# Rescheduling the adaLN modulation accumulation: two chunk groups share the MLP loop, and the layer-0 modulation products move later

A Trainium2 kernel in raw Bass, reviewed for correctness before it was run.

## The reference

~~~python
import jax, jax.numpy as jnp
from jax import lax
import numpy as np
D_MODEL = 1024
BATCH = 1
SEQ = 256
DEPTH = 2
CHUNK = 64
N_MIXERS = 2
GLA_HEADS = 4
GLA_DK = D_MODEL // 2
GLA_DV = D_MODEL
GLA_DK_HEAD = GLA_DK // GLA_HEADS
GLA_DV_HEAD = GLA_DV // GLA_HEADS
GLA_GATE_RANK = 16
GLA_GATE_TAU = 16.0
GLA_IN_WIDTH = 2 * GLA_DK + 2 * GLA_DV + GLA_GATE_RANK
ATT_HEADS = 16
ATT_HEAD_DIM = D_MODEL // ATT_HEADS
LEFT_CHUNKS = 8
BAND = (LEFT_CHUNKS + 1) * CHUNK
MAX_REL = 128
N_REL = 2 * MAX_REL + 1
D_FF = 4 * D_MODEL
DEEPNORM_ALPHA = (2.0 * DEPTH) ** 0.25
DEEPNORM_BETA = (8.0 * DEPTH) ** -0.25
LN_EPS = 1e-5
RMS_EPS = 1e-6
NEG_INF = -1e30
N_GLA_LAYERS = (DEPTH + 1) // 2
N_ATT_LAYERS = DEPTH // 2
def layer_norm(x, g, b):
    xf = x.astype(jnp.float32)
    mu = jnp.mean(xf, -1, keepdims=True)
    var = jnp.mean(jnp.square(xf - mu), -1, keepdims=True)
    return ((xf - mu) * lax.rsqrt(var + LN_EPS)).astype(x.dtype) * g + b
def gla_mixer(u, w_in, w_gk2, b_gk, g_norm, w_out):
    B_, S_, _ = u.shape
    nC = S_ // CHUNK
    proj = u @ w_in
    q, k, v, g, gk_lr = jnp.split(
        proj, [GLA_DK, 2 * GLA_DK, 2 * GLA_DK + GLA_DV, 2 * GLA_DK + 2 * GLA_DV], axis=-1)
    log_a = jax.nn.log_sigmoid((gk_lr @ w_gk2 + b_gk).astype(jnp.float32)) / GLA_GATE_TAU
    def to_chunks(t, hd):
        return t.reshape(B_, nC, CHUNK, GLA_HEADS, hd).transpose(0, 3, 1, 2, 4)
    qc = to_chunks(q.astype(jnp.float32), GLA_DK_HEAD) * (GLA_DK_HEAD ** -0.5)
    kc = to_chunks(k.astype(jnp.float32), GLA_DK_HEAD)
    vc = to_chunks(v.astype(jnp.float32), GLA_DV_HEAD)
    cum = jnp.cumsum(to_chunks(log_a, GLA_DK_HEAD), axis=3)
    e_pos = jnp.exp(cum)
    e_neg = jnp.exp(-cum)
    q_fwd = qc * e_pos
    a_fwd = jnp.einsum('bhntd,bhnsd->bhnts', q_fwd, kc * e_neg)
    a_bwd = jnp.einsum('bhntd,bhnsd->bhnts', qc * e_neg, kc * e_pos)
    lower = jnp.tril(jnp.ones((CHUNK, CHUNK), dtype=bool))
    o_intra = jnp.einsum('bhnts,bhnsv->bhntv', jnp.where(lower, a_fwd, a_bwd), vc)
    k_to_end = kc * jnp.exp(cum[:, :, :, -1:, :] - cum)
    chunk_decay = jnp.exp(cum[:, :, :, -1, :])
    def step(state, inp):
        qs, ke, vv, dec = inp
        o = jnp.einsum('bhtk,bhkv->bhtv', qs, state)
        state = state * dec[..., None] + jnp.einsum('bhtk,bhtv->bhkv', ke, vv)
        return state, o
    s0 = jnp.zeros((B_, GLA_HEADS, GLA_DK_HEAD, GLA_DV_HEAD), jnp.float32)
    _, o_inter = lax.scan(step, s0, (jnp.moveaxis(q_fwd, 2, 0), jnp.moveaxis(k_to_end, 2, 0),
                                     jnp.moveaxis(vc, 2, 0), jnp.moveaxis(chunk_decay, 2, 0)))
    o = o_intra + jnp.moveaxis(o_inter, 0, 2)
    o = o * lax.rsqrt(jnp.mean(jnp.square(o), -1, keepdims=True) + RMS_EPS)
    o = o * g_norm.astype(jnp.float32)[None, :, None, None, :]
    o = o.transpose(0, 2, 3, 1, 4).reshape(B_, S_, GLA_DV).astype(u.dtype)
    return (o * jax.nn.silu(g)) @ w_out
def chunk_attention(u, w_in, b_in, rel_bias, w_out):
    B_, S_, _ = u.shape
    nC = S_ // CHUNK
    q, k, v = jnp.split(u @ w_in + b_in, 3, axis=-1)
    def heads(t):
        return t.reshape(B_, S_, ATT_HEADS, ATT_HEAD_DIM).transpose(0, 2, 1, 3)
    pad = LEFT_CHUNKS * CHUNK
    qc = (heads(q) * (ATT_HEAD_DIM ** -0.5)).reshape(B_, ATT_HEADS, nC, CHUNK, ATT_HEAD_DIM)
    kp = jnp.pad(heads(k), ((0, 0), (0, 0), (pad, 0), (0, 0)))
    vp = jnp.pad(heads(v), ((0, 0), (0, 0), (pad, 0), (0, 0)))
    key_valid = jnp.arange(S_ + pad) >= pad
    rel = jnp.clip(pad + jnp.arange(CHUNK)[:, None] - jnp.arange(BAND)[None, :], -MAX_REL, MAX_REL) + MAX_REL
    bias = rel_bias.astype(jnp.float32)[:, rel]
    def one_chunk(inp):
        qi, start = inp
        kb = lax.dynamic_slice_in_dim(kp, start, BAND, axis=2)
        vb = lax.dynamic_slice_in_dim(vp, start, BAND, axis=2)
        mb = lax.dynamic_slice_in_dim(key_valid, start, BAND)
        s = jnp.einsum('bhtd,bhjd->bhtj', qi, kb).astype(jnp.float32) + bias
        p = jax.nn.softmax(jnp.where(mb, s, NEG_INF), axis=-1).astype(vb.dtype)
        return jnp.einsum('bhtj,bhjd->bhtd', p, vb)
    o = lax.map(one_chunk, (jnp.moveaxis(qc, 2, 0), jnp.arange(nC) * CHUNK))
    o = o.transpose(1, 0, 3, 2, 4).reshape(B_, S_, D_MODEL)
    return o @ w_out
def squared_relu_mlp(u, w1, w2):
    return jnp.square(jax.nn.relu(u @ w1)) @ w2
def first_inputs(seed: int = 0) -> dict:
    key = jax.random.key(seed)
    ks = jax.random.split(key, 16)
    nrm = lambda k, shape, s: jax.random.normal(k, shape, jnp.float32) * s
    D = D_MODEL
    return {
        "x": nrm(ks[0], (BATCH, SEQ, D), 1.0),
        "c": nrm(ks[1], (BATCH, D), 1.0),
        "w_ada": nrm(ks[2], (DEPTH, D, 6 * D), 0.1 * D ** -0.5),
        "b_ada": nrm(ks[3], (DEPTH, 6 * D), 0.02),
        "ln_g": 1.0 + nrm(ks[4], (DEPTH, 2, D), 0.02),
        "ln_b": nrm(ks[5], (DEPTH, 2, D), 0.02),
        "gla_w_in": nrm(ks[6], (N_GLA_LAYERS, D, GLA_IN_WIDTH), D ** -0.5),
        "gla_w_gk2": nrm(ks[7], (N_GLA_LAYERS, GLA_GATE_RANK, GLA_DK), GLA_GATE_RANK ** -0.5),
        "gla_b_gk": nrm(ks[8], (N_GLA_LAYERS, GLA_DK), 0.1),
        "gla_g_norm": 1.0 + nrm(ks[9], (N_GLA_LAYERS, GLA_HEADS, GLA_DV_HEAD), 0.02),
        "gla_w_out": nrm(ks[10], (N_GLA_LAYERS, GLA_DV, D), DEEPNORM_BETA * GLA_DV ** -0.5),
        "att_w_in": nrm(ks[11], (N_ATT_LAYERS, D, 3 * D), D ** -0.5),
        "att_b_in": nrm(ks[12], (N_ATT_LAYERS, 3 * D), 0.02),
        "att_rel_bias": nrm(ks[13], (N_ATT_LAYERS, ATT_HEADS, N_REL), 0.2),
        "att_w_out": nrm(ks[14], (N_ATT_LAYERS, D, D), DEEPNORM_BETA * D ** -0.5),
        "ff_w1": nrm(jax.random.fold_in(ks[15], 0), (DEPTH, D, D_FF), D ** -0.5),
        "ff_w2": nrm(jax.random.fold_in(ks[15], 1), (DEPTH, D_FF, D), DEEPNORM_BETA * D_FF ** -0.5),
    }
def first_block(x, c, w_ada, b_ada, ln_g, ln_b, gla_w_in, gla_w_gk2, gla_b_gk, gla_g_norm, gla_w_out,
              att_w_in, att_b_in, att_rel_bias, att_w_out, ff_w1, ff_w2):
    c_act = jax.nn.silu(c)
    for i in range(DEPTH):
        mods = jnp.split(c_act @ w_ada[i] + b_ada[i], 6, axis=-1)
        sh1, sc1, g1, sh2, sc2, g2 = [m[:, None, :] for m in mods]
        u = x * (1.0 + sc1) + sh1
        j = i // N_MIXERS
        if i % N_MIXERS == 0:
            y = gla_mixer(u, gla_w_in[j], gla_w_gk2[j], gla_b_gk[j], gla_g_norm[j], gla_w_out[j])
        else:
            y = chunk_attention(u, att_w_in[j], att_b_in[j], att_rel_bias[j], att_w_out[j])
        x = layer_norm(DEEPNORM_ALPHA * x + (1.0 + g1) * y, ln_g[i, 0], ln_b[i, 0])
        u = x * (1.0 + sc2) + sh2
        y = squared_relu_mlp(u, ff_w1[i], ff_w2[i])
        x = layer_norm(DEEPNORM_ALPHA * x + (1.0 + g2) * y, ln_g[i, 1], ln_b[i, 1])
    return x
DEPTH_2 = 1
POOL_WIDTH = D_MODEL // 2
POOL_GROUPS = 4
POOL_GROUP_DIM = POOL_WIDTH // POOL_GROUPS
POOL_WINDOWS = (2, 4, 8, 16)
N_HEADS = 8
HEAD_DIM = 64
ATTN_WIDTH = N_HEADS * HEAD_DIM
ROT_DIM = HEAD_DIM // 4
ROPE_THETA = 500000.0
IDX_HEADS = 8
IDX_DIM = 64
TOPK_MAX = 256
Q_BLOCK = 128
N_BRANCH = 2
D_FF_2 = 2816
CONV_WIDTH = 3
EPS = 1e-6
IN_SPLITS = (POOL_WIDTH, ATTN_WIDTH, ATTN_WIDTH, ATTN_WIDTH,
             IDX_HEADS * IDX_DIM, IDX_DIM, IDX_HEADS, N_BRANCH * D_MODEL)
D_IN = POOL_WIDTH + 3 * ATTN_WIDTH + IDX_HEADS * IDX_DIM + IDX_DIM + IDX_HEADS + N_BRANCH * D_MODEL
def rmsnorm(x, g):
    xf = x.astype(jnp.float32)
    y = xf * lax.rsqrt(jnp.mean(xf * xf, axis=-1, keepdims=True) + EPS)
    return (y * g.astype(jnp.float32)).astype(x.dtype)
def rope_partial(x, pos):
    half = ROT_DIM // 2
    inv_freq = 1.0 / (ROPE_THETA ** (jnp.arange(half, dtype=jnp.float32) * 2.0 / ROT_DIM))
    ang = pos[:, None] * inv_freq[None, :]
    cos = jnp.cos(ang)[None, :, None, :]
    sin = jnp.sin(ang)[None, :, None, :]
    xr = x[..., :ROT_DIM].astype(jnp.float32)
    x1, x2 = xr[..., :half], xr[..., half:]
    rot = jnp.concatenate([x1 * cos - x2 * sin, x2 * cos + x1 * sin], axis=-1)
    return jnp.concatenate([rot.astype(x.dtype), x[..., ROT_DIM:]], axis=-1)
def multiscale_pool(u):
    B, S, _ = u.shape
    ug = u.astype(jnp.float32).reshape(B, S, POOL_GROUPS, POOL_GROUP_DIM)
    c0 = jnp.concatenate([jnp.zeros((B, 1, POOL_GROUPS, POOL_GROUP_DIM), jnp.float32),
                          jnp.cumsum(ug, axis=1)], axis=1)
    t = jnp.arange(S)
    outs = []
    for g, w in enumerate(POOL_WINDOWS):
        lo = jnp.maximum(t + 1 - w, 0)
        cg = c0[:, :, g]
        sums = cg[:, 1:] - cg[:, lo]
        cnt = jnp.minimum(t + 1, w).astype(jnp.float32)[None, :, None]
        outs.append(sums / cnt - ug[:, :, g])
    return jnp.stack(outs, axis=2).astype(u.dtype)
def indexed_sparse_attention(q, k, v, iq, ik, iw):
    B, S, H, Dh = q.shape
    k_top = min(TOPK_MAX, S // 4)
    nblk = S // Q_BLOCK
    kpos = jnp.arange(S)
    def to_blocks(a):
        return a.reshape((B, nblk, Q_BLOCK) + a.shape[2:]).swapaxes(0, 1)
    t_blocks = kpos.reshape(nblk, Q_BLOCK)
    def block_fn(args):
        qb, iqb, iwb, tb = args
        s = jnp.einsum('bqhd,bkd->bhqk', iqb, ik).astype(jnp.float32) * (IDX_DIM ** -0.5)
        w = iwb.astype(jnp.float32) * (IDX_HEADS ** -0.5)
        score = jnp.einsum('bqh,bhqk->bqk', w, jax.nn.relu(s))
        causal = kpos[None, :] <= tb[:, None]
        score = jnp.where(causal[None], score, -jnp.inf)
        _, idx = lax.top_k(score, k_top)
        valid = idx <= tb[None, :, None]
        kg = jax.vmap(lambda kb, ib: kb[ib])(k, idx)
        vg = jax.vmap(lambda vb, ib: vb[ib])(v, idx)
        sc = jnp.einsum('bqhd,bqkhd->bhqk', qb, kg).astype(jnp.float32) * (Dh ** -0.5)
        sc = jnp.where(valid[:, None], sc, -jnp.inf)
        p = jax.nn.softmax(sc, axis=-1)
        return jnp.einsum('bhqk,bqkhd->bqhd', p.astype(vg.dtype), vg)
    out = lax.map(block_fn, (to_blocks(q), to_blocks(iq), to_blocks(iw), t_blocks))
    return out.swapaxes(0, 1).reshape(B, S, H * Dh)
def hybrid_mixer(xn, w_in, pool_w, pool_scale, w_pool_proj, w_attn_proj, w_out):
    B, S, _ = xn.shape
    proj = xn @ w_in
    cuts = [int(c) for c in np.cumsum(IN_SPLITS)[:-1]]
    u_pool, q, k, v, iq, ik, iw, gates = jnp.split(proj, cuts, axis=-1)
    pos = jnp.arange(S, dtype=jnp.float32)
    pooled = multiscale_pool(u_pool)
    mixed = jnp.einsum('bsgc,gcd->bsgd', pooled, pool_w).reshape(B, S, POOL_WIDTH) * pool_scale
    y_pool = mixed @ w_pool_proj
    q = rope_partial(q.reshape(B, S, N_HEADS, HEAD_DIM), pos)
    k = rope_partial(k.reshape(B, S, N_HEADS, HEAD_DIM), pos)
    v = v.reshape(B, S, N_HEADS, HEAD_DIM)
    iq = rope_partial(iq.reshape(B, S, IDX_HEADS, IDX_DIM), pos)
    ik = rope_partial(ik.reshape(B, S, 1, IDX_DIM), pos)[:, :, 0]
    o = indexed_sparse_attention(q, k, v, iq, ik, iw)
    y_attn = o @ w_attn_proj
    g = jax.nn.sigmoid(gates.astype(jnp.float32)).reshape(B, S, N_BRANCH, D_MODEL)
    merged = (g[:, :, 0] * y_pool.astype(jnp.float32) + g[:, :, 1] * y_attn.astype(jnp.float32)).astype(xn.dtype)
    return merged @ w_out
def conv_ffn(xn, w_up, conv_w, conv_b, w_down):
    h = xn @ w_up
    C = h.shape[-1]
    h = lax.conv_general_dilated(h, conv_w[:, None, :].astype(h.dtype), window_strides=(1,),
                                 padding=[(CONV_WIDTH - 1, 0)],
                                 dimension_numbers=('NWC', 'WIO', 'NWC'),
                                 feature_group_count=C) + conv_b
    a, b = jnp.split(h, 2, axis=-1)
    return (jax.nn.silu(a) * b) @ w_down
def second_inputs(seed: int = 0) -> dict:
    key = jax.random.key(seed)
    ks = jax.random.split(key, 16)
    f32 = jnp.float32
    nrm = lambda k, shape, fan: jax.random.normal(k, shape, f32) * (fan ** -0.5)
    L = DEPTH_2
    return {
        "x": jax.random.normal(ks[0], (BATCH, SEQ, D_MODEL), f32),
        "norm_mix_g": 1.0 + 0.05 * jax.random.normal(ks[1], (L, D_MODEL), f32),
        "w_in": nrm(ks[2], (L, D_MODEL, D_IN), D_MODEL),
        "pool_w": nrm(ks[3], (L, POOL_GROUPS, POOL_GROUP_DIM, POOL_GROUP_DIM), POOL_GROUP_DIM),
        "pool_scale": 1.0 + 0.1 * jax.random.normal(ks[4], (L, POOL_WIDTH), f32),
        "w_pool_proj": nrm(ks[5], (L, POOL_WIDTH, D_MODEL), POOL_WIDTH),
        "w_attn_proj": nrm(ks[6], (L, ATTN_WIDTH, D_MODEL), ATTN_WIDTH),
        "w_out": nrm(ks[7], (L, D_MODEL, D_MODEL), D_MODEL),
        "norm_ffn_g": 1.0 + 0.05 * jax.random.normal(ks[8], (L, D_MODEL), f32),
        "w_up": nrm(ks[9], (L, D_MODEL, 2 * D_FF_2), D_MODEL),
        "conv_w": nrm(ks[10], (L, CONV_WIDTH, 2 * D_FF_2), CONV_WIDTH),
        "conv_b": 0.02 * jax.random.normal(ks[11], (L, 2 * D_FF_2), f32),
        "w_down": nrm(ks[12], (L, D_FF_2, D_MODEL), D_FF_2),
        "norm_final_g": 1.0 + 0.05 * jax.random.normal(ks[13], (D_MODEL,), f32),
    }
def second_block(x, norm_mix_g, w_in, pool_w, pool_scale, w_pool_proj, w_attn_proj, w_out,
              norm_ffn_g, w_up, conv_w, conv_b, w_down, norm_final_g):
    h = x
    for l in range(DEPTH_2):
        h = h + hybrid_mixer(rmsnorm(h, norm_mix_g[l]), w_in[l], pool_w[l], pool_scale[l],
                             w_pool_proj[l], w_attn_proj[l], w_out[l])
        h = h + conv_ffn(rmsnorm(h, norm_ffn_g[l]), w_up[l], conv_w[l], conv_b[l], w_down[l])
    return rmsnorm(h, norm_final_g)
def setup_inputs(seed=0):
    out = dict(first_inputs(seed))
    for name, value in second_inputs(seed + 1).items():
        if name != "x":
            out[name + "_2"] = value
    return out
def reference(
    x, c, w_ada, b_ada, ln_g, ln_b, gla_w_in, gla_w_gk2, gla_b_gk, gla_g_norm, gla_w_out,
    att_w_in, att_b_in, att_rel_bias, att_w_out, ff_w1, ff_w2, norm_mix_g_2, w_in_2, pool_w_2,
    pool_scale_2, w_pool_proj_2, w_attn_proj_2, w_out_2, norm_ffn_g_2, w_up_2, conv_w_2,
    conv_b_2, w_down_2, norm_final_g_2,
):
    x = first_block(
        x, c, w_ada, b_ada, ln_g, ln_b, gla_w_in, gla_w_gk2, gla_b_gk, gla_g_norm, gla_w_out,
        att_w_in, att_b_in, att_rel_bias, att_w_out, ff_w1, ff_w2,
    )
    return second_block(
        x, norm_mix_g_2, w_in_2, pool_w_2, pool_scale_2, w_pool_proj_2, w_attn_proj_2, w_out_2,
        norm_ffn_g_2, w_up_2, conv_w_2, conv_b_2, w_down_2, norm_final_g_2,
    )
_drawn_inputs = setup_inputs
def setup_inputs(seed=0):
    import zlib
    import numpy as np
    out = dict(_drawn_inputs(seed))
    spreads = {}
    factors = {'gla_b_gk': 4.377,
     'gla_g_norm': 6.865,
     'att_b_in': 4.776,
     'att_rel_bias': 4.151,
     'conv_b_2': 4.264}
    for name, (base, spread) in spreads.items():
        noise = np.random.default_rng([zlib.crc32(name.encode()), seed]).standard_normal(out[name].shape)
        drawn = base * np.exp(spread * noise) if base else spread * noise
        out[name] = __import__('jax').numpy.asarray(drawn.astype(out[name].dtype))
    for name, factor in factors.items():
        out[name] = (out[name] * factor).astype(out[name].dtype)
    return out
~~~

## The kernel before

This version passed the check below.

Parts that the change does not touch are left out, as marked.

~~~python
from contextlib import ExitStack
import numpy as np
import concourse.bass as bass
from concourse import mybir
F32 = mybir.dt.float32
F32R = mybir.dt.float32r
I32 = mybir.dt.int32
ACT = mybir.ActivationFunctionType
ALU = mybir.AluOpType
AX = mybir.AxisListType
P = 128
D = 1024
KT = D // P
S = 256
ST = S // P
DEPTH = 2
CHUNK = 64
NCH = S // CHUNK
GLA_H, GLA_DK, GLA_DV, GLA_RANK = 4, 128, 256, 16
ATT_H, HD = 16, 64
MAX_REL = 128
D_FF = 4096
ALPHA = (2.0 * DEPTH) ** 0.25
LN_EPS, RMS_EPS = 1e-5, 1e-6
NEG = -1e30
TAKEN = -3e38
POOL_WINDOWS = (2, 4, 8, 16)
ATT2_H = 8
IDX_H = 8
ROT = 16
ROPE_THETA = 500000.0
TOPK = min(256, S // 4)
D_FF2 = 2816
FT2 = D_FF2 // P
CW = 2048
N_RAW, N_SPLIT, N_ADA_RING = 4, 2, 3
ADA_COLS = 6 * D
ADA_CHUNKS = KT * ADA_COLS // CW
# ... lines 39 to 48 left out
SIZES = chunk_sizes()
VEC_PARTS = [("c", KT), ("b_ada", DEPTH * 48), ("ln_g", 4 * KT), ("ln_b", 4 * KT), ("b_gk", 4),
             ("g_norm", 8), ("att_b", 24), ("pool_scale", 4), ("norm_mix", 8), ("norm_ffn", 8),
             ("conv_b", 2 * FT2), ("conv_w", 3 * 2 * FT2), ("norm_final", 8)]
VEC = {}
# ... lines 54 to 57 left out
N_VEC = _at
class Tok:
    def __init__(self, sem, base, loop=None, step=None):
        self.sem, self.base, self.loop, self.step = sem, base, loop, step
    def value(self, loop, i):
# ... lines 63 to 68 left out
class Lag:
    def __init__(self, tok=None, back=1):
        self.tok, self.back = tok, back
    def bind(self, tok):
        self.tok = tok
    @property
    def sem(self):
        return self.tok.sem
    def value(self, loop, i):
# ... lines 78 to 82 left out
class Queues:
    def __init__(self, nc, sem):
        self.nc, self.sem = nc, sem
        self.items = {k: [] for k in ("pe", "act", "dve", "pool", "sp")}
# ... lines 87 to 113 left out
    def dve(self, make, *waits, inc=True):
        return self.add("dve", make, waits, inc)
    def pool(self, make, *waits, inc=True):
        return self.add("pool", make, waits, inc)
    def repeat(self, n, body):
        loop = Loop(n)
# ... lines 120 to 129 left out
    def emit(self, name, e):
        seen = {}
        def wait(w, loop):
            inside = loop is not None and w.loop is loop if isinstance(w, Tok) else True
            if inside:
                e.wait_ge(w.sem, w.value(loop, loop.i))
                return
            v = w.value(None, None)
            if seen.get(id(w.sem), 0) < v:
                e.wait_ge(w.sem, v)
                if loop is None:
                    seen[id(w.sem)] = v
# ... lines 142 to 158 left out
def build(nc, weights, ada, vecs, x_in, w_gk2, rel_bias, pool_w, rope, pool_count, out):
    with ExitStack() as ctx:
        def sb(name, shape, dt=F32):
            return ctx.enter_context(nc.sbuf_tensor(name, shape, dt))
        def sem(name):
            return ctx.enter_context(nc.semaphore(name))
# ... lines 165 to 209 left out
        ps = ctx.enter_context(nc.psum_tensor("ps", [P, 8, 512], F32))
# ... lines 211 to 286 left out
        def products(hi, lo, wide, nk, outs, m_hi, m_lo, k0=0, ready=None, fresh=True, token_major=False):
# ... lines 288 to 290 left out
            for n, (o, bank) in enumerate(outs):
                for k in range(nk):
# ... lines 293 to 297 left out
                    else:
                        c = slice(n * P, (n + 1) * P)
                        a, al, b, bl = wh[:, k, c], wl[:, k, c], m_hi[:, k0 + k, :], m_lo[:, k0 + k, :]
                        tri = [(a, b), (a, bl), (al, b)]
                    extra = ready[k] if ready is not None and n == 0 else ()
                    first.append((o, tri[0][0], tri[0][1], start, 0, extra))
                    first.append((o, tri[1][0], tri[1][1], False, 0, ()))
# ... lines 305 to 307 left out
        def project(evac, wide=256, token_major=False, first=False):
# ... lines 309 to 313 left out
            if w >= 2:
                free = Tok(bank_free[b], w // 2, q.loop, 2 if q.loop else None)
                if q.loop and q.uses == 2:
                    free.step = 1
            n_out = ST if token_major else wide // P
# ... lines 319 to 339 left out
        def project_job(evac, wide=256):
# ... lines 341 to 344 left out
            return job([(work[b][:, n * S:(n + 1) * S], b) for n in range(wide // P)], (act_hi, act_lo), wide=wide,
                       waits=[Tok(bank_free[b], w // 2)] if w >= 2 else [],
                       evac=lambda done: evac(view, done, bank_free[b]))
        def run_pair(one, two, ready, share=3, hook=None):
            seen = set()
            def emit(c, group, extra=(), last=False):
                o, a, b, start, kind, _ = group
                w = list(extra)
                if c["j"] not in seen:
                    w += [at_chunk(hi_full[c["j"] % N_SPLIT], c["j"], N_SPLIT, 1), *c["waits"]]
                    seen.add(c["j"])
                if kind and (c["j"], "lo") not in seen:
                    w.append(at_chunk(lo_full[c["j"] % N_SPLIT], c["j"], N_SPLIT, 1))
                    seen.add((c["j"], "lo"))
                pe(lambda e: e.matmul(o, a, b, start=start, stop=False, skip_group_check=True), *w,
                   inc=chunk_done if last else None)
            rest = [g for k in two["k"] for g in k]
            nk = len(one["k"])
            for k, groups in enumerate(one["k"]):
                if hook and k == hook[0]:
                    hook[1]()
                for n, g in enumerate(groups):
                    emit(one, g, [ready[k]] if n == 0 else (), last=(k, n) == (nk - 1, len(groups) - 1))
                if k < nk - 1:
                    for g in rest[:share]:
                        emit(two, g)
                    rest = rest[share:]
            for n, g in enumerate(rest):
                emit(two, g, last=n == len(rest) - 1)
            done = []
            for c in (one, two):
                done.append(finished(c["j"], c["on_done"]))
                if c["evac"]:
                    c["evac"](done[-1])
            return done
        def y_tiles(first, n):
            return [(y_acc[:, first + i, :], 2 + (first + i) // 2) for i in range(n)]
        DEPTH_GROUPS = ADA_COLS // CW
        IN_LOOP = ADA_CHUNKS + KT + 1
        ada_state = {"to_load": [*range(IN_LOOP + 1), *range(IN_LOOP + KT - 1, DEPTH * ADA_CHUNKS)], "here": []}
        def load_ada(slot, used=None):
            if ada_state["to_load"]:
                n = ada_state["to_load"].pop(0)
                t = q.add("pool", lambda e: e.dma_start(ada_raw[slot][:, :], ada[n]), [used], ada_full[slot], 16)
                ada_state["here"].append((n, slot, t))
        def ada_of(n):
            g = n // KT % (ADA_COLS // CW)
            return ada_acc[:, g * CW:(g + 1) * CW]
        def ada_chunk():
            n, slot, landed = ada_state["here"].pop(0)
            k, a = n % KT, ada_of(n)
            if k == 0:
                t = q.add("dve", lambda e: e.tensor_scalar(a, ada_raw[slot][:, :], c_act[:, 0:1], None, ALU.mult),
                          [landed, ada_state["c"]], ada_used)
            else:
                t = q.add("dve", lambda e: e.scalar_tensor_tensor(
                    out=a, in0=ada_raw[slot][:, :], scalar=c_act[:, k:k + 1], in1=a, op0=ALU.mult, op1=ALU.add),
                    [landed, ada_state["tok"]], ada_used)
            ada_state["tok"] = ada_state["group", n // KT] = t
            load_ada(slot, t)
        def ada_chunks_in_loop(loop):
            n, slot, landed = ada_state["here"].pop(0)
            assert n == IN_LOOP and loop.n == KT - 2
            a, lag = ada_of(n), Lag()
            t = q.add("dve", lambda e: e.scalar_tensor_tensor(
                out=a, in0=ada_raw[slot][:, :], scalar=c_act[:, bass.ds(loop.i + 1, 1)], in1=a, op0=ALU.mult,
                op1=ALU.add), [Tok(landed.sem, landed.base, loop, 16), lag, ada_state["tok"]], ada_used)
            lag.bind(t)
            ada_state["tok"] = t
            t = q.add("pool", lambda e: e.dma_start(
                ada_raw[slot][:, :], ada[bass.ds(loop.i + n + 1, 1), :, :].squeeze(0)), [t], ada_full[slot], 16)
            ada_state["here"].insert(0, (n + KT - 2, slot, t))
        def mods_of(layer, g):
            first = 16 * g
            w = stream["bank"]
            stream["bank"] += 1
            bank = work[w % 2]
            free = Tok(bank_free[w % 2], w // 2) if w >= 2 else None
            for n in range(16):
                t = pe(lambda e, n=n: e.matmul(bank[:, n:n + P], ada_acc[:, (first + n) * P:(first + n + 1) * P],
                                               ones_sq[:, :], start=True, stop=True, skip_group_check=True),
                       *((ada_state["group", DEPTH_GROUPS * layer + g], consts, free) if n == 0 else ()), inc=True if n == 15 else None)
            b = VEC["b_ada"] + 48 * layer + first
            ada_state["mods"] = q.add("dve", lambda e: e.tensor_tensor(
                mods[layer][:, first:first + 16], bank[:, 0:16], vec[:, b:b + 16], ALU.add), [t], bank_free[w % 2])
            return ada_state["mods"]
        def mod(layer, which, n=None):
            if n is None:
                return mods[layer][:, which * KT:(which + 1) * KT]
            return mods[layer][:, which * KT + n:which * KT + n + 1]
        t_vec = q.add("sp", lambda e: e.dma_start(vec[:, :], vecs), [], vec_in, 16)
        t_load = [t_vec, q.add("sp", lambda e: e.dma_start(res[:, :, :], x_in), [Tok(ada_used, 3)], x_arrived, 16)]
        for slot in range(N_ADA_RING):
            load_ada(slot)
        consts = [pool(lambda e: e.memset(ones_sq[:, :], 1.0)),
                  pool(lambda e: e.memset(ones_d[:, :], 1.0 / D)),
                  pool(lambda e: e.memset(minus_half[:, :], -0.5))]
        t = pool(lambda e: e.memset(ident[:, :], 0.0))
        consts.append(pool(lambda e: e.affine_select(out=ident[:, :], in_=ident[:, :], compare_op=ALU.not_equal,
                                                     fill=1.0, base=0, pattern=[[-1, P]], channel_multiplier=1), t))
        consts = consts[-1]
        ar = Arena("gla")
# ... lines 447 to 464 left out
        t_w2 = q.add("sp", lambda e: e.dma_start(g_w2[:, :], w_gk2), [], w2_in, 16)
        pool(lambda e: e.memset(g_scan, 1.0))
        t = pool(lambda e: e.memset(g_fwd[:, :], 1.0))
        pool(lambda e: e.memset(g_bwd[:, :], 1.0))
        for i in range(2):
            t = pool(lambda e, i=i: e.memset(a_at[i][:, :, :], 0.0))
        scan_v = g_scan.rearrange("p (c t) -> p c t", t=CHUNK)
        fwd_v, bwd_v = (m[:, :].rearrange("p (a t) -> p a t", a=ST) for m in (g_fwd, g_bwd))
        pool(lambda e: e.memset(scan_v[:, :, 0:1], 0.0), t)
        pool(lambda e: e.affine_select(out=fwd_v, in_=fwd_v, compare_op=ALU.is_ge, fill=0.0, base=0,
                                       pattern=[[0, ST], [1, P]], channel_multiplier=-1))
        t = pool(lambda e: e.affine_select(out=bwd_v, in_=bwd_v, compare_op=ALU.is_gt, fill=0.0, base=0,
                                           pattern=[[0, ST], [-1, P]], channel_multiplier=1))
        pool(lambda e: e.memset(fwd_v[0:CHUNK, :, CHUNK:P], 0.0), t)
        gla_consts = pool(lambda e: e.memset(bwd_v[CHUNK:P, :, 0:CHUNK], 0.0), t)
        def queue_weight_loads():
            j = 0
            while j < len(SIZES):
                run = 1
                pat = SIZES[j:j + 4]
                while SIZES[j + 4 * run:j + 4 * run + 4] == pat and j >= 4:
                    run += 1
                if run >= 2:
                    j0 = j
                    def body(loop):
                        for u in range(4):
                            jj = j0 + u
                            size = SIZES[jj]
                            freed = Tok(lo_full[jj % 2], (jj - 4) // 2 + 1, q.loop, 2)
                            q.add("sp", lambda e, jj=jj, size=size: e.dma_start(
                                weight_raw[jj % 4][:, 0:size],
                                weights[bass.ds(loop.i * 4 + jj, 1), :, 0:size].squeeze(0)),
                                [freed], raw_full[jj % 4], 16)
                    q.repeat(run, body)
                    j += 4 * run
                else:
                    size = SIZES[j]
                    freed = Tok(lo_full[j % 2], (j - 4) // 2 + 1) if j >= 4 else Tok(ada_used, 5 + j)
                    q.add("sp", lambda e, j=j, size=size: e.dma_start(weight_raw[j % 4][:, 0:size],
                                                                      weights[j, :, 0:size]),
# ... lines 505 to 526 left out
        def pipelined(n, first, second, before=None):
# ... lines 528 to 535 left out
            return out
        def root_sum(k, n, tile, tok, free=()):
            for t in range(ST):
                mm = pe(lambda e, t=t: e.matmul(ps[:, 7, t * P:(t + 1) * P], tile[:, t * P:(t + 1) * P], ones_sq[:, :],
# ... lines 540 to 557 left out
        def ln_begin(gate_t, y_view=None, release=None):
# ... lines 559 to 561 left out
            def mean(b):
# ... lines 563 to 566 left out
                return t
            def on_bank(b, tok):
                if b:
                    mean(b - 1)
# ... lines 571 to 576 left out
        def ln_root(mean_t):
# ... lines 578 to 590 left out
            return root_spread(rstd_ps, root_of(mm, D, LN_EPS)), [[c, s] for c, s in zip(cent, sq) for _ in range(2)]
        def layer_norm_stage(idx, closing, sc, sh, next_vec_t):
            _, z, last_mean = closing
            g0, b0 = VEC["ln_g"] + KT * idx, VEC["ln_b"] + KT * idx
# ... lines 595 to 623 left out
            return ready, late
        def last_layer_norm(idx, closing):
            g0, b0 = VEC["ln_g"] + KT * idx, VEC["ln_b"] + KT * idx
            _, z, last_mean = closing
# ... lines 628 to 643 left out
        def rms_begin(x_toks):
            x, end = [], []
            def on_bank(b, tok):
                c = slice(2 * b, 2 * b + 2)
                x.append(dve(lambda e: e.tensor_tensor(res[:, c, :], y_acc[:, c, :], res[:, c, :], ALU.add),
# ... lines 649 to 718 left out
        TAU = 1.0 / 16.0
# ... lines 720 to 753 left out
        U_AT = (0, 2, 1)
# ... lines 755 to 759 left out
        def gla_scores(h):
            prev = gh.get(h - 1)
            for t in range(ST):
                c = slice(t * P, (t + 1) * P)
                pe(lambda e, t=t, c=c: e.matmul(a_ps[:, t, :], g_kn[:, h, c], g_q[:, h, c], start=True, stop=True,
                                                skip_group_check=True), kn_t[h // 2], qf_t[h // 2], gate_read, prev and prev["a"])
                pe(lambda e, t=t, c=c: e.matmul(a_ps[:, 2 + t, :], g_kp[:, h, c], g_qn[:, h, c], start=True,
                                                stop=True, skip_group_check=True), kp_t[h // 2], qn_t[h // 2])
            for t in range(ST):
                c = slice(t * P, (t + 1) * P)
                sc = pe(lambda e, t=t, c=c: e.matmul(ket_ps[:, t, :], g_k[:, h, c], ident[:, :], is_transpose=True,
                                                     start=True, stop=True, skip_group_check=True),
                        ke_t[h // 2], consts, prev and prev["ket"], inc=True if t else None)
            A = a_of[h]
            t = dve(lambda e: e.copy_predicated(A, fwd_v.bitcast(I32), a_ps[:, 0:2, :]), sc, gla_consts, a_zero[h])
# ... lines 775 to 777 left out
        def gla_states(h):
            prev = gh.get(h - 1)
            for c in (0, 2, 1):
                p0 = CHUNK * (c % 2)
                u = pe(lambda e, c=c, p0=p0: e.matmul(u_ps[:, U_AT[c], :], ket_of[h][p0:p0 + CHUNK, c // 2, :],
                                                      g_v[p0:p0 + CHUNK, c // 2, h * GLA_DV:(h + 1) * GLA_DV],
                                                      start=True, stop=True, skip_group_check=True),
                       gh[h]["ket"], box["v"][h], prev and prev["st"], gate_read, inc=True if c == 1 else None)
            st = act(lambda e: e.activation(g_st[:, 0, :], u_ps[:, 0, :], ACT.Copy), u, prev and prev["o_mm"])
            for c in (1, 2):
                st = dve(lambda e, c=c: e.scalar_tensor_tensor(
                    out=g_st[:, c, :], in0=g_st[:, c - 1, :], scalar=g_dec[:, h * NCH + c:h * NCH + c + 1],
                    in1=u_ps[:, U_AT[c], :], op0=ALU.mult, op1=ALU.add), st, dec_t, u, prev and prev["o_mm"])
            gh[h]["st"] = st
        def gla_out(h):
            prev = gh.get(h - 1)
            first = True
            for v in range(2):
                for t in range(ST):
                    vs = slice(h * GLA_DV + v * P, h * GLA_DV + (v + 1) * P)
                    pe(lambda e, v=v, t=t, vs=vs, first=first: e.matmul(
                        o_ps[:, v, t * P:(t + 1) * P], g_v[:, t, vs], a_of[h][:, t, :], start=first, stop=False,
                        skip_group_check=True), gh[h]["a"], prev and prev["o"])
                    first = False
            for v in range(2):
# ... lines 803 to 808 left out
            sq = act(lambda e: e.activation(square[:, 0:2, :], dev[:, 2 * h:2 * h + 2, :], ACT.Square), o,
                     prev and prev["ms"], ready)
            gh[h].update(o_mm=o_mm, o=o, sq=sq)
        def gla_sums(h):
# ... lines 813 to 815 left out
        def gla_norm(h):
            prev = gh.get(h - 1)
            r = root_spread(head_root_ps, gh[h]["dg"], [prev and prev["og"], gh[GLA_H - 1]["ket"]])
            gh[h]["og"] = dve(lambda e: e.tensor_tensor(
                dev[:, 2 * h:2 * h + 2, :], dev[:, 2 * h:2 * h + 2, :],
# ... lines 821 to 824 left out
                    step(n - first)
        for n in range(4):
            def evac_v(b, done, s, n=n):
                box.setdefault("v", []).append(
                    q.add("act", lambda e: e.activation(g_v[:, :, n * 256:(n + 1) * 256], b, ACT.Copy), [done], s))
            project(evac_v, token_major=True)
            gla_scores(n)
            gla_step(n)
            for _ in range((1, 1, 2, 1)[n]):
                ada_chunk()
        def evac_g(n):
            def evac(b, done, s):
                sg = g_sg[:, 2 * n:2 * n + 2, :]
                t = act(lambda e: e.activation(sg, b, ACT.Sigmoid), done)
                box.setdefault("sg", []).append(
                    q.add("dve", lambda e: e.tensor_tensor(sg, sg, b, ALU.mult), [t, done], s))
            return evac
        gated = {}
        def gated_head(h):
            for k in (2 * h, 2 * h + 1):
                gated[k] = dve(lambda e, k=k: e.scalar_tensor_tensor(
                    out=dev[:, k, :], in0=dev[:, k, :], scalar=v_of("g_norm", k), in1=g_sg[:, k, :], op0=ALU.mult,
                    op1=ALU.mult), gh[h]["og"], box["sg"][h])
        for n in range(4):
            project(evac_g(n))
            gla_step(GLA_H + n)
            gated_head(n)
            for _ in range((3, 3, 4, 3)[n]):
                ada_chunk()
            if n in (1, 3):
                mods_of(0, 1 + n // 2)
        in_done = Tok(chunk_done, stream["j"])
        out_ready = pipelined(
            KT, lambda k: [gated[k], act(lambda e: e.activation(act_hi[:, k, :], dev[:, k, :], ACT.Copy), gated[k],
                                         in_done)],
            lambda k, ht: dve(lambda e: e.tensor_tensor(act_lo[:, k, :], dev[:, k, :], act_hi[:, k, :].bitcast(F32),
                                                        ALU.subtract), ht, in_done))
        y_free = [gh[GLA_H - 1]["st"], gh[GLA_H - 1]["a"], gh[GLA_H - 1]["og"]]
        def out_projection(ready, on_bank, ada_n=0, waits=None, where=None, hook=None, between=None):
            m = (act_hi, act_lo)
            where = where or y_tiles(0, KT)
            after = lambda n: (lambda tok: on_bank(n, tok))
            run_pair(*[job(where[2 * n:2 * n + 2], m, waits=[waits(n)], on_done=after(n)) for n in range(2)], ready,
                     hook=hook)
            if between:
                between()
            for _ in range(ada_n):
                ada_chunk()
            for n in range(2, 4):
                done = accumulate(where[2 * n:2 * n + 2], m, waits=[waits(n)], on_done=after(n), hold=n == 3)
            return done
        def everything():
            return [Tok(q.done[k], q.count[q.done[k]]) for k in ("act", "dve", "pe", "pool")
                    if q.count.get(q.done[k])] + [Tok(chunk_done, stream["j"])]
        def up_down(ready, y_read, n_blocks, n_tiles, evac_up, buffers, closing, late=None, fill=None):
            hid_hi, hid_lo = buffers
            buf = {("y", 0): None, ("y", 1): None, ("split", 0): None, ("split", 1): None}
            base_j = stream["j"]
            def evac_of(i, block):
                p = i % 2
                def evac(b, done, s):
                    buf[("split", p)] = evac_up(block, p, b, done, s, buf[("y", p)], buf[("split", p)])
                return evac
            def up(i, block, first=False):
                project(evac_of(i, block), first=first)
            def down(i, fresh=False, on_bank=None):
                p = i % 2
                j, hi, lo = next_chunk()
                if on_bank:
                    return products_by_bank(j, products(hi, lo, D, n_tiles, y_tiles(0, KT), hid_hi[p], hid_lo[p],
                                                        fresh=False), [buf[("split", p)]], on_bank)
                buf[("y", p)] = chunk_products(
                    j, products(hi, lo, D, n_tiles, y_tiles(0, KT), hid_hi[p], hid_lo[p], fresh=fresh),
                    waits=[buf[("split", p)], y_read if fresh else None])
                return buf[("y", p)]
            run_pair(project_job(evac_of(0, 0)), project_job(evac_of(1, 1)), ready)
            if late:
                late()
# ... lines 903 to 906 left out
            def body(loop):
                lags = {}
                for key in buf:
                    lags[key] = Lag()
                    buf[key] = [lags[key], buf[key]]
                up(0, lambda: loop.i * 2 + 2)
# ... lines 913 to 915 left out
                if fill:
                    ada_chunks_in_loop(loop)
                for key, lag in lags.items():
                    lag.bind(buf[key][-1] if isinstance(buf[key], list) else buf[key])
            q.uses = 2
            q.repeat(n_loop, body)
# ... lines 922 to 932 left out
            if fill:
                mods_of(1, 0)
            down(0)
            done = down(1, on_bank=closing[0])
            assert stream["j"] == base_j + 2 * n_blocks and n_blocks % 2 == 0
            return done
        def mlp(tag, ready, y_read, closing, late, fill=None):
            ar = Arena(tag)
            relu_buf = [ar(f"relu{i}", [P, 2, S]) for i in range(2)]
            sq_buf = [ar(f"sq{i}", [P, 2, S]) for i in range(2)]
            hid_hi = [ar(f"hi{i}", [P, 2, S], F32R) for i in range(2)]
            hid_lo = [ar(f"lo{i}", [P, 2, S], F32R) for i in range(2)]
            free = state["arena_free"]
            def evac_up(block, p, b, done, s, y_tok, split_tok):
                r = q.add("dve", lambda e: e.tensor_scalar(relu_buf[p][:, :, :], b, 0.0, None, ALU.max),
                          [done, split_tok, free], s)
                h = act(lambda e: e.activation(hid_hi[p][:, :, :], relu_buf[p][:, :, :], ACT.Square), r, y_tok)
                t = dve(lambda e: e.tensor_tensor(sq_buf[p][:, :, :], relu_buf[p][:, :, :], relu_buf[p][:, :, :],
                                                  ALU.mult), r)
                lo = dve(lambda e: e.tensor_tensor(hid_lo[p][:, :, :], sq_buf[p][:, :, :],
                                                   hid_hi[p][:, :, :].bitcast(F32), ALU.subtract), h, t, y_tok)
                return lo
            done = up_down(ready, y_read, D_FF // 256, 2, evac_up, (hid_hi, hid_lo), closing, late, fill)
            state["arena_free"] = everything()
            return done
        def gate_plus_one(layer, which):
            return dve(lambda e: e.tensor_scalar(gate1[:, :], mod(layer, which), 1.0, None, ALU.add),
                       ada_state["mods"], state.get("z"))
        state["dev_free"] = out_ready
        state["ps_free"] = [gh[GLA_H - 1]["og"], gh[GLA_H - 1]["o"], out_ready]
        closing = ln_begin(gate_plus_one(0, 2))
        out_projection(out_ready, closing[0], ada_n=4, waits=lambda n: y_free)
        state["arena_free"] = everything()
        ready, late = layer_norm_stage(0, closing, mod(0, 4), mod(0, 3), ada_state["mods"])
        closing = ln_begin(gate_plus_one(0, 5))
        mlp("mlp0", ready, state["z"], closing, late, fill=ada_chunk)
        ready, late = layer_norm_stage(1, closing, mod(1, 1), mod(1, 0), ada_state["mods"])
        def attention(tag, qs, ks, vs, n_heads, bias_of, out_tile, s_sb, pt_sb, stats, free):
            h_of = {}
            s_ps = [ps[:, 2 + i, 0:3 * P] for i in range(2)]
            pt_ps = [ps[:, 4 + i, 0:3 * P].rearrange("p (a n) -> p a n", a=3) for i in range(2)]
            o_ps = [ps[:, 6 + i, 0:S] for i in range(2)]
            n_pt = len(pt_sb)
            def part(h):
                p0 = HD * (h % 2)
                return slice(p0, p0 + HD), h // 2
            def scores(h, q_tok):
                rows, n = part(h)
                sp, s = s_ps[h % 2], s_sb[h % 2]
                old = h_of.get(h - 2, {})
                pe(lambda e: e.matmul(sp[:, 0:P], qs[rows, n, 0:P], ks[rows, n, 0:P], start=True, stop=True,
                                      skip_group_check=True), q_tok, old.get("biased"), free)
                mm = pe(lambda e: e.matmul(sp[:, P:3 * P], qs[rows, n, P:S], ks[rows, n, :], start=True, stop=True,
                                           skip_group_check=True), inc=True)
                b0, b1, b_tok = bias_of(h)
                t0 = dve(lambda e: e.scalar_tensor_tensor(out=s[:, 0:P], in0=sp[:, 0:P], scalar=HD ** -0.5, in1=b0,
                                                          op0=ALU.mult, op1=ALU.add), mm, b_tok, old.get("turned"), free)
                t1 = dve(lambda e: e.scalar_tensor_tensor(out=s[:, P:3 * P], in0=sp[:, P:3 * P], scalar=HD ** -0.5,
                                                          in1=b1, op0=ALU.mult, op1=ALU.add), mm, b_tok)
# ... lines 992 to 1032 left out
        N_PT = 8
        at_pt = [ar(f"pt{i}", [P, 3, P]) for i in range(N_PT)]
        N_BIAS = 4
# ... lines 1036 to 1040 left out
        def load_bias(h, free):
            r = h % N_BIAS
            t = q.add("pool", lambda e: e.dma_start(at_bias[r][:, :], rel_bias[h]), free, bias_full[r], 16)
            masked.append(pool(lambda e: e.memset(at_bias[r][0:CHUNK, S - CHUNK:S], NEG), t))
        for h in range(N_BIAS):
            load_bias(h, [arena_free])
# ... lines 1047 to 1058 left out
        late()
        ada_chunk()
        ada_chunk()
        for n in (2, 3):
            project(qk_job(n))
            ada_chunk()
        def out_tile1(n, o, toks):
            return dve(lambda e: e.tensor_scalar(square[:, n, :], o, v_of("att_b", 16 + n), None, ALU.add), toks,
                       state["dev_free"])
        def bias1(h):
            b = at_bias[h % N_BIAS]
            return b[:, P:S], b[:, :], masked[h]
        scores, turn, values = attention("att", at_q, at_k, at_v, ATT_H, bias1, out_tile1, at_s,
                                         [x[:, :, :] for x in at_pt], at_st, [arena_free, state["ps_free"]])
        def scores1(h):
            scores(h, qk_toks[0:2 * (h // 4 + 1)])
            if h + N_BIAS < ATT_H:
                load_bias(h + N_BIAS, [Tok(q.done["dve"], q.count[q.done["dve"]])])
        out_tiles = []
        def values1(h):
            t = values(h, v_toks[h // 4])
            if t:
                out_tiles.append(t)
        def evac_v1(n):
            def evac(b, done, s):
                v_toks.append(q.add("act", lambda e: e.activation(
                    at_v[:, :, n * 256:(n + 1) * 256], b, ACT.Copy), [done, arena_free], s))
            return evac
        before = []
        for slot, heads in enumerate([(0, 1), (2,), (3,), (4,), (5,), (6, 7), (8, 9), (10, 11)]):
            for h in heads:
                scores1(h)
            if slot < 4:
                project(evac_v1(slot), token_major=True)
            else:
                project(qk_job(slot))
            if slot < 3:
                ada_chunk()
            for h in before:
                values1(h)
            for h in heads:
                turn(h)
            before = heads
        in_done = Tok(chunk_done, stream["j"])
        scores1(12)
        scores1(13)
        for h in before:
            values1(h)
        mods_of(1, 1)
        turn(12)
        turn(13)
        scores1(14)
        scores1(15)
        values1(12)
        values1(13)
        mods_of(1, 2)
        turn(14)
        turn(15)
        def hi_part(n):
            return act(lambda e: e.activation(act_hi[:, n, :], square[:, n, :], ACT.Copy), out_tiles[n], in_done)
        def lo_part(n, hi):
            return dve(lambda e: e.tensor_tensor(act_lo[:, n, :], square[:, n, :], act_hi[:, n, :].bitcast(F32),
                                                 ALU.subtract), hi, in_done)
        his = [hi_part(n) for n in range(7)]
# ... lines 1123 to 1129 left out
        first_bank = [stream["bank"] % 2, (stream["bank"] + 1) % 2]
        uses = [Tok(bank_free[b], (stream["bank"] + i) // 2) for i, b in enumerate(first_bank)]
        stream["bank"] += 2
        y_view = [work[first_bank[k // 2]][:, (k % 2) * S:(k % 2 + 1) * S] if k < 4 else y_acc[:, k, :]
                  for k in range(KT)]
        y_where = [(y_view[k], first_bank[k // 2] if k < 4 else 2 + k // 2) for k in range(KT)]
        closing = ln_begin(gate_plus_one(1, 2), y_view, {k: bank_free[first_bank[k // 2]] for k in (1, 3)})
        fr = []
        out_projection(att_ready, closing[0], waits=lambda n: uses[n] if n < 2 else fr, where=y_where,
                       hook=(6, last_heads), between=lambda: fr.append(everything()))
        state["arena_free"] = fr
        ready, late = layer_norm_stage(2, closing, mod(1, 4), mod(1, 3), ada_state["mods"])
        closing = ln_begin(gate_plus_one(1, 5))
        mlp("mlp1", ready, state["z"], closing, late)
        sums = last_layer_norm(3, closing)
        ready = rms_stage("norm_mix", state["x"], sums)
        ar = Arena("mix")
# ... lines 1147 to 1170 left out
        rope_tmp = [nc.alloc_sbuf_tensor_at(f"mix_rope{i}", [P, 2, S], F32, offset=mix_at + 4 * (4 + 2 * i) * S)
                    for i in range(2)]
        t_tab = [q.add("pool", lambda e, a=a, b=b: e.dma_start(a, b), [arena_free], s, 16)
                 for a, b, s in ((m_tab[:, :], rope, tables_in[0]), (m_cnt[:, :, :], pool_count, tables_in[1]),
                                 (m_pw[:, :, :], pool_w, tables_in[2]))]
# ... lines 1176 to 1179 left out
        def index_job():
# ... lines 1181 to 1198 left out
            def evac(done):
                box["ik"] = act(lambda e: e.activation(m_ik[:, :], bank[:, 0:S], ACT.Copy), done, arena_free)
                box["iw"] = q.add("act", lambda e: e.activation(
                    m_iw[:, :, :], bank[:, S:S + 16].rearrange("p (t h) -> p t h", t=2), ACT.Copy,
                    scale=IDX_H ** -0.5), [done, arena_free], bank_free[w % 2])
            return {"j": j, "waits": [Tok(bank_free[w % 2], w // 2)], "on_done": None, "evac": evac, "k": by_tile}
        rope_state = {"free": [m_ps_free, arena_free]}
        def rope_tiles(x, n, tok):
            rp = ps[:, 7, 0:n * S].rearrange("p (a t) -> p a t", a=n)
            mm = pe(lambda e: e.matmul(rp, rot_t, x, start=True, stop=True, skip_group_check=True), tok, t_tab,
# ... lines 1209 to 1382 left out
        def merge(h):
            def f(tok):
                cs = [slice(4 * h + 2 * i, 4 * h + 2 * i + 2) for i in range(2)]
                a = [dve(lambda e, c=c: e.tensor_tensor(square[:, c, :], square[:, c, :], y_acc[:, c, :], ALU.mult),
# ... lines 1387 to 1397 left out
        for h in range(2):
            accumulate(y_tiles(4 * h, 4), (m_mix_hi, m_mix_lo), nk=4, wide=512, waits=[y_free],
                       ready=pool_state["ready"] if h == 0 else None, on_done=gate_pool(h))
        for h in range(2):
# ... lines 1402 to 1405 left out
        state["ps_free"] = [state["ps_free"], y_free]
        out_projection(merged_ready, on_bank, waits=lambda n: prod2[n])
        state["arena_free"] = everything()
        state["x"] = [x for x in x_tiles for _ in range(2)]
# ... lines 1410 to 1537 left out
def kernel(**inputs):
# ... lines 1539 to 1559 left out
    args = [nc.dram_tensor(k, v.shape, mybir.dt.from_np(v.dtype), kind="ExternalInput").ap() for k, v in arrays.items()]
    out = nc.dram_tensor("out", (P, KT, S), F32, kind="ExternalOutput").ap()
# ... lines 1562 to 1565 left out
~~~

## The change

The modulation vectors come from 48 streamed chunks of the ada weights, accumulated on VectorE through a three-slot ring. The change moves work out of the crowded GLA gate projections. The first MLP's hardware loop now advances two layer-1 groups per trip instead of one, so fewer chunks need to be finished beforehand. `mods_of(0, 1)` and `mods_of(0, 2)` are placed nearer to where their results are first needed, and one more chunk is taken during attention.

~~~diff
--- before.py
+++ after.py
@@ -379,10 +379,11 @@
             return done
         def y_tiles(first, n):
             return [(y_acc[:, first + i, :], 2 + (first + i) // 2) for i in range(n)]
         DEPTH_GROUPS = ADA_COLS // CW
-        IN_LOOP = ADA_CHUNKS + KT + 1
-        ada_state = {"to_load": [*range(IN_LOOP + 1), *range(IN_LOOP + KT - 1, DEPTH * ADA_CHUNKS)], "here": []}
+        IN_LOOP = [ADA_CHUNKS + KT * g for g in range(2)]
+        ada_state = {"here": [], "to_load": [
+            *range(ADA_CHUNKS), *IN_LOOP, *[n + 1 for n in IN_LOOP], *range(ADA_CHUNKS + 2 * KT, DEPTH * ADA_CHUNKS)]}
         def load_ada(slot, used=None):
             if ada_state["to_load"]:
                 n = ada_state["to_load"].pop(0)
                 t = q.add("pool", lambda e: e.dma_start(ada_raw[slot][:, :], ada[n]), [used], ada_full[slot], 16)
@@ -402,19 +403,23 @@
                     [landed, ada_state["tok"]], ada_used)
             ada_state["tok"] = ada_state["group", n // KT] = t
             load_ada(slot, t)
         def ada_chunks_in_loop(loop):
-            n, slot, landed = ada_state["here"].pop(0)
-            assert n == IN_LOOP and loop.n == KT - 2
-            a, lag = ada_of(n), Lag()
-            t = q.add("dve", lambda e: e.scalar_tensor_tensor(
-                out=a, in0=ada_raw[slot][:, :], scalar=c_act[:, bass.ds(loop.i + 1, 1)], in1=a, op0=ALU.mult,
-                op1=ALU.add), [Tok(landed.sem, landed.base, loop, 16), lag, ada_state["tok"]], ada_used)
-            lag.bind(t)
-            ada_state["tok"] = t
-            t = q.add("pool", lambda e: e.dma_start(
-                ada_raw[slot][:, :], ada[bass.ds(loop.i + n + 1, 1), :, :].squeeze(0)), [t], ada_full[slot], 16)
-            ada_state["here"].insert(0, (n + KT - 2, slot, t))
+            assert loop.n == KT - 2
+            after = []
+            for first in IN_LOOP:
+                n, slot, landed = ada_state["here"].pop(0)
+                assert n == first + 1
+                a, lag = ada_of(n), Lag()
+                t = q.add("dve", lambda e, a=a, slot=slot: e.scalar_tensor_tensor(
+                    out=a, in0=ada_raw[slot][:, :], scalar=c_act[:, bass.ds(loop.i + 1, 1)], in1=a, op0=ALU.mult,
+                    op1=ALU.add), [Tok(landed.sem, landed.base, loop, 16), lag, ada_state["group", n // KT]], ada_used)
+                lag.bind(t)
+                ada_state["tok"] = ada_state["group", n // KT] = t
+                t = q.add("pool", lambda e, n=n, slot=slot: e.dma_start(
+                    ada_raw[slot][:, :], ada[bass.ds(loop.i + n + 1, 1), :, :].squeeze(0)), [t], ada_full[slot], 16)
+                after.append((n + KT - 2, slot, t))
+            ada_state["here"][:0] = after
         def mods_of(layer, g):
             first = 16 * g
             w = stream["bank"]
             stream["bank"] += 1
@@ -848,12 +853,12 @@
         for n in range(4):
             project(evac_g(n))
             gla_step(GLA_H + n)
             gated_head(n)
-            for _ in range((3, 3, 4, 3)[n]):
+            for _ in range((1, 2, 2, 1)[n]):
                 ada_chunk()
-            if n in (1, 3):
-                mods_of(0, 1 + n // 2)
+            if n == 2:
+                mods_of(0, 1)
         in_done = Tok(chunk_done, stream["j"])
         out_ready = pipelined(
             KT, lambda k: [gated[k], act(lambda e: e.activation(act_hi[:, k, :], dev[:, k, :], ACT.Copy), gated[k],
                                          in_done)],
@@ -871,8 +876,11 @@
             for _ in range(ada_n):
                 ada_chunk()
             for n in range(2, 4):
                 done = accumulate(where[2 * n:2 * n + 2], m, waits=[waits(n)], on_done=after(n), hold=n == 3)
+                if n == 2 and ada_n:
+                    ada_chunk()
+                    mods_of(0, 2)
             return done
         def everything():
             return [Tok(q.done[k], q.count[q.done[k]]) for k in ("act", "dve", "pe", "pool")
                     if q.count.get(q.done[k])] + [Tok(chunk_done, stream["j"])]
@@ -960,9 +968,9 @@
                        ada_state["mods"], state.get("z"))
         state["dev_free"] = out_ready
         state["ps_free"] = [gh[GLA_H - 1]["og"], gh[GLA_H - 1]["o"], out_ready]
         closing = ln_begin(gate_plus_one(0, 2))
-        out_projection(out_ready, closing[0], ada_n=4, waits=lambda n: y_free)
+        out_projection(out_ready, closing[0], ada_n=3, waits=lambda n: y_free)
         state["arena_free"] = everything()
         ready, late = layer_norm_stage(0, closing, mod(0, 4), mod(0, 3), ada_state["mods"])
         closing = ln_begin(gate_plus_one(0, 5))
         mlp("mlp0", ready, state["z"], closing, late, fill=ada_chunk)
@@ -1091,9 +1099,9 @@
             if slot < 4:
                 project(evac_v1(slot), token_major=True)
             else:
                 project(qk_job(slot))
-            if slot < 3:
+            if slot < 4:
                 ada_chunk()
             for h in before:
                 values1(h)
             for h in heads:
~~~

## The check

The check is the build for the chip, then a run in the instruction-level simulator with its race detector on. The run must end, and the outputs must be finite and agree with the reference within bounds. The ways it can end:

A. it passes
B. a data race: two accesses to the same memory (SBUF, PSUM or DRAM) that nothing orders, a PSUM bank conflict among them
C. a semaphore race: a wait that different increments can meet, or an increment or clear that is not ordered with a wait and can change what the wait sees
D. deadlock or hang: instructions wait on each other for ever, whether the build finds the cycle, the simulator stops, or the run times out
E. NaN or inf turns up in an output or on the way
F. wrong values: finite, but they differ from the reference by more than the check allows
G. a read of memory that was never written or still holds another tile's data, or an access out of bounds
H. the build refuses the kernel: no space, an operand or instruction that the hardware rules do not allow, or a check of the builder such as low-precision accumulation
I. the chip stops the program with an error

## The review, before the run

Constants: `ADA_CHUNKS` is 24, a group is 8 chunks, `IN_LOOP` is [24, 32], the ring has 3 slots and the loop makes 6 trips.

**Chunk counts before the loop.** The old assert required 33 chunks consumed. The visible calls gave 5 + 13 + 4 = 22, so the omitted lines hold 11. The new calls give 5 + 6 + 3 + 1 = 15, and with 11 that is 26: chunks 0..23, 24 and 32. Chunks 25 and 33 are then at the front, so `assert n == first + 1` holds. The load order 24, 32, 25, 33, 40 puts 25 in slot 2, 33 in slot 0 and 40 in slot 1. The two loop streams therefore use different slots and different `ada_full` semaphores.

**Loop trips.** Trip i consumes 25+i and 33+i, both with `c_act` column i+1, which is the right k. It loads 26+i and 34+i, ending at 31 and 39. `n + KT - 2` gives 31 and 39, and `[:0] = after` puts them ahead of 40. The lambdas bind `a`, `slot` and `n` as defaults, so the Python loop does not alias them.

**Semaphores.** Each `ada_full[slot]` rises by 16 per trip and is waited for at `landed.base + 16*i`. `ada_used` now rises by 2 per trip. With N increments before the loop, the lags wait for N-1+2i and N+2i, each naming the same group's previous update. This needs the step to be derived from all increments in the body. That code is omitted, but `q.done["dve"]` already rises several times per trip. The reload waits for `t`, so no slot is overwritten while VectorE reads it.

**`ada_acc` reuse.** Chunk 24 overwrites group 0's columns and chunk 32 group 1's, with no explicit wait on PE. Both follow, in VectorE order, the `mods_of` evacuation that waited for PE's last matmul. Chunk 40 likewise follows `mods_of(0, 2)`.

**Completeness of groups.** If the 11 omitted chunks all come early, 21 are done at `mods_of(0, 1)`, which needs 16, and 26 at `mods_of(0, 2)`, which needs 24. Up to two could instead sit in the few omitted lines ahead of the MLP loop without breaking either bound.

**Consumers.** `gate_plus_one(0, 2)` reads columns 16..23, which `mods_of(0, 1)` writes. Slots 3, 4 and 5 are read after `out_projection` and wait on the newer `ada_state["mods"]`.

**PSUM.** `mods_of(0, 2)` now runs between two output accumulations. Its matmuls use `start=True`, which the Trainium skill's PSUM page says clears written-bits over the whole bank. It targets a `work` bank, while the open sums use `y_tiles` in banks 2..5. Bank use changes from g0 g1 m1 g2 g3 m2 to g0 g1 g2 m1 g3 m2. The total and m2's parity are unchanged, and `Tok(bank_free[w % 2], w // 2)` still counts releases. The mean sums cannot sit in banks 0 or 1, because the attention call keeps y there.

**Deadlock.** The new PE group waits for VectorE work queued earlier, and its evacuation follows it. Pool reloads wait only for already queued VectorE updates. No cycle appears.

**After the loop.** Ten chunks remain where nine did. Visible calls rise from 7 to 8 through `if slot < 4`, leaving two omitted calls in both versions, so all 48 are consumed. Chunk 39 precedes `mods_of(1, 1)` and chunk 47 precedes `mods_of(1, 2)`.

**Least trusted place.** `mods_of(1, 0)` previously found group 3 complete before the loop; now it needs chunk 31 first. That requires at least one of the two omitted calls to lie between `q.repeat(n_loop, body)` and `mods_of(1, 0)`. The argument `fill=ada_chunk` is a callable, and eleven lines are omitted exactly there. The omitted lines before attention's `late()` look filled by the qk helper and its first pair. If neither call is there, one k-tile of the layer-1 shift and scale would be missing, giving finite wrong values.

**Numerics.** Each group keeps its accumulation order k = 0..7.

Chances: A 85%, B 3%, C 2%, D 2%, E 0.5%, F 5%, G 0.5%, H 1.5%, I 0.5%.

Forecast: A

## The result

The version passed the check.

## An earlier try

An earlier version of this change gave wrong values:

~~~text
output 0 (1, 256, 1024): relative error 2.069e-02 (under 2e-2 is asked for); farthest at (0, 247, 1008): 0.15301266312599182 for -0.009692966938018799
~~~

From that version to this one:

~~~diff
--- before.py
+++ after.py
@@ -1094,19 +1094,19 @@
             return evac
         before = []
         for slot, heads in enumerate([(0, 1), (2,), (3,), (4,), (5,), (6, 7), (8, 9), (10, 11)]):
             for h in heads:
                 scores1(h)
             if slot < 4:
                 project(evac_v1(slot), token_major=True)
             else:
                 project(qk_job(slot))
-            if slot < 3:
+            if slot < 4:
                 ada_chunk()
             for h in before:
                 values1(h)
             for h in heads:
                 turn(h)
             before = heads
         in_done = Tok(chunk_done, stream["j"])
         scores1(12)
         scores1(13)
~~~

## Which parts matter

Each of these was run through the same check:

- the change without its part at lines 406 to 416 (from `n, slot, landed = ada_state["here"].pop(0)`) of the kernel before: was refused by the build ("AssertionError:  /   line 925, in up_down: q.repeat(n_loop, body) /   line 122, in repeat: body(loop)")
- the change without its part at lines 964 to 964 (from `out_projection(out_ready, closing[0], ada_n=4, waits=lambda n: y_free)`) of the kernel before: was refused by the build ("AssertionError:  /   line 929, in up_down: q.repeat(n_loop, body) /   line 122, in repeat: body(loop)")

## Why

**Counts at loop entry.** `ada_chunks_in_loop` takes two chunks off the front of `here` and checks each with `assert n == first + 1`. The build got through, so chunks 25 and 33 stood there. Given the order in `to_load`, exactly 26 chunks had been consumed: 0..23, 24 and 32.

The run with `ada_n=4` kept confirms how tight this is. With `ada_n=4` kept, a 27th chunk, 25, is consumed early. Chunk 33 is then at the front, 33 is not 25, and the build stops with an AssertionError in `body(loop)`. With the old loop body kept, `assert n == IN_LOOP` compares an integer with a list, which is the same refusal.

**Counts after the loop.** Six trips consume 25..30 and 33..38. The last trip loads 31 and 39. `ada_state["here"][:0] = after` puts these ahead of 40, so ten chunks remain: 31, 39 and 40..47.

No visible assertion guards this end. `load_ada` does nothing once `to_load` is empty, and `mods_of` accepts whichever token last stood in `ada_state["group", ...]`. A surplus `ada_chunk()` would pop an empty list and stop the build. A missing one is silent in the build.

The earlier try was that slip. It had `if slot < 3`, one call fewer, and gave relative error 2.069e-02 against 2e-2. The chunks are taken in order, so, if the omitted lines after the loop hold two calls, the one left over is 47, the k = 7 part of group 5. `mods_of(1, 2)` then formed layer 1's modulation columns 32..47 (its second scale and gate) from an incomplete sum. `if slot < 4` restores the call, and that single line separates the failing run from the passing one.

**Two accumulations in one loop.** Positions 26, 27 and 28 in the ring fall in slots 2, 0 and 1, so chunks 25, 33 and 40 use different slots and different `ada_full` semaphores. Each update waits for its own landing, `Tok(landed.sem, landed.base, loop, 16)`, and each reload waits for its update, `[t]`. The lambdas bind `a=a`, `slot=slot` and `n=n`. Without these, both deferred instructions would use the second group's values (not run).

**Reuse of `ada_acc`.** Chunk 24 overwrites group 0's columns and chunk 32 group 1's. Both come later on VectorE than the evacuation in `mods_of`, which waits for `t`, the last matmul's token (the call for group 0 stands in omitted lines; its shift and scale are needed by the GLA input). Chunk 40 follows `mods_of(0, 2)` in the same way.

**Tokens of layer 0.** `gate_plus_one(0, 2)` reads columns 16..23 and waits for `mods_of(0, 1)`. `layer_norm_stage(0, ...)` takes `ada_state["mods"]` after `out_projection`, when it is already `mods_of(0, 2)`. Taking the token before that call would have left the reads of scale columns 32..39 with the older token (not run).

**Not settled.** `mods_of(1, 0)` now needs chunk 31 first, so an `ada_chunk` call must lie between `q.repeat(n_loop, body)` and it. Those lines are left out. The pass does not prove it: one missing chunk exceeded the bound only by 2.069e-02 to 2e-2, and the passing version's error is not printed. Where else the omitted calls stand is not shown either.

## On a chip

Nothing shown ran on a chip. The code gives each ring slot its own DMA semaphore, which agrees with the Trainium skill's DMA page on keeping two in-flight transfers off one semaphore; whether two reloads per trip stay hidden behind the MLP, and how the simulator's numerics compare with the chip's, is left open.

## The review in hindsight

The forecast was right. The step that decided it was the count: "that is 26: chunks 0..23, 24 and 32", then "Ten chunks remain where nine did", met by `if slot < 4`. The assertion confirmed the first number in the build, and the earlier try, one call short, agrees with the second.

One real gap: the review filed the tail count as a plain tally. It did not say that the tail, unlike loop entry, has no visible assertion, so that one call fewer would build, run and quietly leave chunk 47 out. That is where the earlier try went wrong.

It gave its least trust to chunk 31 before `mods_of(1, 0)`, which is a fair doubt. It named finite wrong values as the consequence, but did not ask whether the check's bound would notice one missing k-tile.

## What to carry to other kernels

When a change alters how many items a hardware loop consumes, recount the items before, inside and after it, and check that every accumulation group is complete at the place where it is read. An assertion at loop entry can catch a wrong count before the loop; a shortfall after it can build and run unless something checks that the list is empty. One missing slice of a small correction may exceed the error bound only narrowly, as 2.069e-02 against 2e-2 did here, so a pass alone is weak proof that nothing was left out.
